# A change to a kernel

A Trainium2 kernel in Tile. Each change is traced through the code before it is run; then its result is given, and at the end why.

## The inputs

From the reference program:

~~~python
D_MODEL = 2048
BATCH = 1
SEQ = 256
DEPTH = 1
N_MIXERS = 3
N_HEADS = 16
HEAD_DIM = D_MODEL // N_HEADS
D_FF = 4 * D_MODEL
CONV_WIDTH = 31
MOBA_BLOCK = 256
MOBA_TOPK = 3
MOBA_Q_CHUNK = 16
FOX_Q_BLOCK = 128
NORM_EPS = 1e-6
NEG_INF = -1e30
LAYER_MIXERS = tuple(i % N_MIXERS for i in range(DEPTH))
N_CONV = LAYER_MIXERS.count(0)
N_MOBA = LAYER_MIXERS.count(1)
N_FOX = LAYER_MIXERS.count(2)
HEAD_DIM_2 = 128
N_HEADS_A = D_MODEL // 256
N_KV_A = max(1, N_HEADS_A // 4)
N_HEADS_B = D_MODEL // 256
GRID_W = 64
NA_ROWS = 8
NA_COLS = 16
Q_BLOCK = 128
ROPE_THETA = 10000.0
ROPE_AXIS_DIM = HEAD_DIM_2 // 2
D_FF_2 = -(-(8 * D_MODEL) // (3 * 256)) * 256
IN_SPLITS = (
    N_HEADS_A * HEAD_DIM_2,
    N_KV_A * HEAD_DIM_2,
    N_KV_A * HEAD_DIM_2,
    N_HEADS_B * HEAD_DIM_2,
    N_HEADS_B * HEAD_DIM_2,
    N_HEADS_B * HEAD_DIM_2,
    D_MODEL,
    D_MODEL,
)
D_IN = sum(IN_SPLITS)
_drawn_inputs = setup_inputs
def setup_inputs(seed=0):
    out = dict(first_inputs(seed))
    for name, value in second_inputs(seed + 1).items():
        if name != "x":
            out[name + "_2"] = value
    return out
def setup_inputs(seed=0):
    import zlib
    import numpy as np
    out = dict(_drawn_inputs(seed))
    spreads = {}
    factors = {'norm1_g': 4.596,
     'norm2_g': 3.33,
     'conv_b_in': 4.764,
     'conv_ln_g': 4.229,
     'conv_ln_b': 4.739,
     'conv_b_out': 2.927,
     'b_ada_2': 5.749,
     'norm1_w_2': 8.0,
     'q_norm_w_2': 8.0,
     'k_norm_w_2': 8.0,
     'nat_rpb_2': 51.242,
     'norm2_w_2': 6.909,
     'conv_dw_b': 3.667}
    for name, (base, spread) in spreads.items():
        noise = np.random.default_rng([zlib.crc32(name.encode()), seed]).standard_normal(out[name].shape)
        drawn = base * np.exp(spread * noise) if base else spread * noise
        out[name] = jnp.asarray(drawn.astype(out[name].dtype))
    for name, factor in factors.items():
        out[name] = (out[name] * factor).astype(out[name].dtype)
    return out
~~~

## The kernel

This version passes the check below. Parts that the changes do not touch are left out, as marked.

~~~python
import math
from contextlib import ExitStack, contextmanager
import numpy as np
import concourse.bass as bass
import concourse.tile as tile
from concourse import mybir
F32 = mybir.dt.float32
F32R = mybir.dt.float32r
AF = mybir.ActivationFunctionType
ALU = mybir.AluOpType
AX = mybir.AxisListType
P = 128
D = 2048
KB = D // P
S = 256
HD = 128
GRID_W = 64
NA_ROWS = 8
NA_COLS = 16
CONV_W = 31
D_FF = 8192
D_FF2 = 5632
EPS = 1e-6
SCALE = HD ** -0.5
FF_GROUPS = (16, 14, 14)
AHEAD = 1
CONV_PACE = 1.1
LN_STEPS = 6
WOUT_PACE = 1.2
MLP_PACE = 0.64
MERGE_PACE = 1.5
FFN_PACE = 0.18
QKV_PACE = 0.3
EARLY = 6
SLICES = 8
NATIVE = (8, 11, 14)
PE_CONV = (4, 10, 14, 15)
POOL_CONV = (1, 3, 5, 7, 9, 12)
NPROD = 8
NU = 7
PAD = 4
TAPS = 8
POOL_TAPS = 8
LAG = 2
RING = 6
QKV_ORDER = [8, 9, 10, 11, *range(8)] + [b + i for i in range(8) for b in (12, 20, 28)]
_VEC = [
    ("c", 16), ("c_2", 16), ("norm1_g", 16), ("norm2_g", 16), ("mod_b", 96),
    ("conv_b_in", 32), ("conv_dw_b", 16), ("conv_ln_g", 16), ("conv_ln_b", 16),
    ("conv_b_out", 16), ("norm1_w_2", 16), ("norm2_w_2", 16), ("b_ada_2", 96),
    ("final_w_2", 16), ("q_norm_w_2", 1), ("k_norm_w_2", 1), ("conv_dw_w", 16 * CONV_W),
    ("conv_pe_w", 32 * len(PE_CONV)),
]
VOFF = {}
_o = 0
for _n, _w in _VEC:
    VOFF[_n] = _o
    _o += _w
NVEC = _o
C_ID, C_COS, C_SIN, C_ROT, C_FLIP, C_MASK, C_REP, NCONST = 0, 128, 384, 640, 768, 896, 960, 992
class Builder:
    def __init__(self, ctx, tc, a):
        self.tc, self.nc, self.a = tc, tc.nc, a
        pool = lambda n, b, **k: ctx.enter_context(tc.tile_pool(name=n, bufs=b, **k))
        self.big = pool("big", 1)
        self.wp = pool("wp", 4)
        self.sp = pool("sp", 4)
        self.tp = pool("tp", 8)
        self.ps = pool("ps", 5, space=bass.MemoryType.PSUM)
        self.n = 0
# ... lines 71 to 73 left out
        self.between = None
        self.plan, self.ahead = self.weights(), []
    @contextmanager
    def in_order(self):
        block = self.nc.cur_bb.bb.instructions
        n = len(block)
        yield
        last = {}
        for i in block[n:]:
            if i.engine in last:
                self.tc.add_manual_dep(
                    i, last[i.engine],
                    mybir.DependencyInfo(mybir.DependencyClass.NoSync, mybir.DependencyReason.DATA),
                    reason="in_order")
            last[i.engine] = i.name
    def nm(self, s):
        self.n += 1
        return f"{s}_{self.n}"
    def t1(self, w=S):
        return self.tp.tile([P, w], F32, tag="t1", name=self.nm("t1"))
    def t2(self):
        return self.tp.tile([P, 2, S], F32, tag="t2", bufs=2, name=self.nm("t2"))
    def small(self, w=16):
        return self.tp.tile([P, w], F32, tag="sm", bufs=4, name=self.nm("sm"))
    def keep(self, shape, name):
        return self.big.tile(shape, F32, tag=name, name=name)
    def mmps(self):
        return self.ps.tile([P, 2 * S], F32, tag="mm", name=self.nm("mm"))
    def aux(self):
        return self.ps.tile([P, 2 * S], F32, tag="aux", bufs=3, name=self.nm("aux"))
    def vec(self, name, i=0, n=1):
        o = VOFF[name] + i
        return self.vecs[:, o:o + n]
    def split(self, hi, lo, src):
        self.nc.scalar.copy(hi, src)
        self.nc.vector.tensor_tensor(out=lo, in0=src, in1=hi, op=ALU.subtract)
    def weights(self):
        a = self.a
        out = []
        for j in range(EARLY, 16):
            out += [(a["conv_in"][16 + j], 16, j not in NATIVE), (a["conv_in"][j], 16)]
        out += [(a["conv_out"][j], 16) for j in range(16)]
        for g in range(4):
            out += [(a["w1"][g * 16 + j], 16) for j in range(16)]
            out += [(a["w2"][j][:, g * D:(g + 1) * D], 16) for j in range(16)]
        out += [(a["win"][b], 16) for b in QKV_ORDER]
        out += [(a["win"][b], 16) for b in (36, 52)]
        for j in range(16):
            if j < 15:
                out += [(a["win"][b + j + 1], 16) for b in (36, 52)]
            out.append((a["oab"][j], 16))
        out += [(a["wout"][j], 16) for j in range(16)]
        f0 = 0
        for n in FF_GROUPS:
            out += [((a["wg"] if j % 2 == 0 else a["wu"])[f0 + j // 2], 16) for j in range(2 * n)]
            out += [(a["wd"][j][:, f0 * P:(f0 + n) * P], n) for j in range(16)]
            f0 += n
        return out
    def take(self):
        while self.plan and len(self.ahead) <= AHEAD:
            self.ahead.append(self.load_w(*self.plan.pop(0)))
        return self.ahead.pop(0)
    def load_w(self, src, nk=16, parted=True):
        w = self.wp.tile([P, nk, P], F32, tag="wf", name=self.nm("wf"))
        self.nc.sync.dma_start(out=w, in_=src.rearrange("p (k c) -> p k c", c=P))
        if not parted:
            return w
        parts = []
        for k0 in range(0, nk, 8):
            n = min(8, nk - k0)
            wh = self.sp.tile([P, n, P], F32R, tag="wh", name=self.nm("wh"))
            wl = self.sp.tile([P, n, P], F32R, tag="wl", name=self.nm("wl"))
            self.nc.scalar.copy(wh, w[:, k0:k0 + n, :])
            if self.between:
                self.between()
            self.nc.vector.tensor_tensor(out=wl, in0=w[:, k0:k0 + n, :], in1=wh, op=ALU.subtract)
            parts.append((wh, wl))
        return parts
    def mm(self, ps, w, k, x, first, last):
        wh, wl = w[k // 8]
        h, l = wh[:, k % 8, :], wl[:, k % 8, :]
        full = x.rearrange("p a t -> p (a t)")
        def main():
            self.nc.tensor.matmul(ps, lhsT=h, rhs=full, start=first, stop=last, skip_group_check=True)
        def corr():
            self.nc.tensor.matmul(ps[:, :S], lhsT=l, rhs=x[:, 0, :], start=False, stop=False, skip_group_check=True)
        if last:
            corr()
            main()
        else:
            main()
            corr()
    def mm_one(self, w, x, nk):
        ps = self.mmps()
        for k in range(nk):
            wh, wl = w[k // 8]
            h, l = wh[:, k % 8, :], wl[:, k % 8, :]
            for i, (a, b) in enumerate(((h, 0), (h, 1), (l, 0))):
                self.nc.tensor.matmul(ps[:, :S], lhsT=a, rhs=x[:, k, b], start=(k == 0 and i == 0),
                                      stop=(k == nk - 1 and i == 2))
        return ps
    def mm_group(self, ws, x, ks, xs=None):
        xs = xs or ks
        pss = [self.mmps() for _ in ws]
        for i, (k, kx) in enumerate(zip(ks, xs)):
            for ps, w in zip(pss, ws):
                self.mm(ps, w, k, x[:, kx], i == 0, i == len(ks) - 1)
        return pss
    def linear(self, n, x, nk, evict, step=None, lead=3):
        j = 0
        while j < n:
            g = lead if j == 0 else 1
            g = min(g, n - j)
            ws = [self.take() for i in range(g)]
            pss = self.mm_group(ws, x, list(range(nk)))
            for i in range(g):
                evict(j + i, pss[i])
                if step:
                    step()
            j += g
    def total(self, ps, bias=None, out=None):
        nc = self.nc
        tb = self.t1()
        s = self.t1() if out is None else out
        if bias is None:
            nc.scalar.copy(tb, ps[:, S:])
        else:
            nc.scalar.activation(tb, ps[:, S:], AF.Identity, bias=bias)
        nc.vector.tensor_tensor(out=s, in0=ps[:, :S], in1=tb, op=ALU.add)
        return s
    def mod_part(self, src, part, cvec, bias, out):
        nc = self.nc
        H = D // 2
        red = self.small()
        for half in range(2):
            acc = self.wp.tile([P, H], F32, tag="acc", bufs=1, name=self.nm("acc"))
            c0 = part * D + half * H
            for k in range(0, KB, 2):
                w = self.wp.tile([P, 2, H], F32, tag="wf", name=self.nm("wm"))
                nc.sync.dma_start(out=w, in_=src[k * P:(k + 2) * P, c0:c0 + H].rearrange("(k p) c -> p k c", p=P))
                for i in range(2):
                    if k + i == 0:
                        nc.vector.tensor_scalar_mul(acc, w[:, 0], cvec[:, 0:1])
                    else:
                        nc.vector.scalar_tensor_tensor(out=acc, in0=w[:, i], scalar=cvec[:, k + i:k + i + 1], in1=acc,
                                                       op0=ALU.mult, op1=ALU.add)
                yield
            for g in range(2):
                tr = self.aux()
                for j in range(4):
                    nc.tensor.transpose(tr[:, j * P:(j + 1) * P], acc[:, (4 * g + j) * P:(4 * g + j + 1) * P],
                                        self.ident)
                nc.vector.tensor_reduce(out=red[:, 8 * half + 4 * g:8 * half + 4 * g + 4],
                                        in_=tr.rearrange("p (j k) -> p j k", k=P), op=ALU.add, axis=AX.X)
        nc.vector.tensor_add(out=out, in0=red, in1=bias)
        yield
    def mod_part_pe(self, src, part, cpad, bias, out):
        nc = self.nc
        row = self.aux()
        for k in range(KB):
            w = self.wp.tile([P, D], F32, tag="wf", name=self.nm("wm"))
            nc.sync.dma_start(out=w, in_=src[k * P:(k + 1) * P, part * D:(part + 1) * D])
            for j in range(4):
                nc.tensor.matmul(row[32 * j:32 * j + 32, :], lhsT=cpad[:, k], rhs=w[:, j * 512:(j + 1) * 512],
                                 start=(k == 0), stop=(k == KB - 1), skip_group_check=True)
            yield
        rows = self.t2().rearrange("p a t -> p (a t)")
        nc.scalar.copy(rows, row)
        tr = self.aux()
        for b in range(4):
            nc.tensor.transpose(tr[:, b * P:(b + 1) * P], rows[:, b * P:(b + 1) * P], self.ident)
        nc.vector.tensor_tensor(out=out.rearrange("p (j b) -> p j b", j=4),
                                in0=tr.rearrange("p (b j c) -> p j b c", b=4, j=4)[:, :, :, 0],
                                in1=bias.rearrange("p (j b) -> p j b", j=4), op=ALU.add)
        yield
    def run(self, gen):
        for _ in gen:
            pass
    def pace(self, rate, wait=0):
        self.rate, self.due = rate, -wait * rate
    def step(self, n=None):
        self.due += self.rate if n is None else n
        while self.due >= 1 and self.jobs:
            self.due -= 1
            while self.jobs:
                try:
                    next(self.jobs[0])
                    break
                except StopIteration:
                    self.jobs.pop(0)
        if not self.jobs:
            self.due = 0.0
    def flush(self):
        while self.jobs:
            self.step(1)
    def advance(self):
        for g in list(self.stages):
            try:
                next(g)
            except StopIteration:
                self.stages.remove(g)
    def rstd(self, ps, out=None):
        nc = self.nc
        v, y, t = self.t1(), self.t1(), self.t1()
        nc.scalar.activation(y, ps, AF.Abs_reciprocal_sqrt, bias=self.eps)
        nc.vector.tensor_scalar_add(v, ps, EPS)
        nc.vector.tensor_tensor(out=t, in0=y, in1=y, op=ALU.mult)
        nc.vector.scalar_tensor_tensor(out=t, in0=t, scalar=-0.5, in1=v, op0=ALU.mult, op1=ALU.mult)
        r = self.t1() if out is None else out
        nc.vector.scalar_tensor_tensor(out=r, in0=t, scalar=1.5, in1=y, op0=ALU.add, op1=ALU.mult)
        return r
    def warm_rsqrt(self, src):
        d = self.small(1)
        self.nc.scalar.activation(d, src, AF.Abs_reciprocal_sqrt, scale=0.0, bias=self.eps)
    def square_sum(self, ps, src, j):
        nc = self.nc
        if j == 0:
            self.sqs = self.tp.tile([P, S], F32, tag="sqs", bufs=1, name=self.nm("sqs"))
            nc.scalar.activation(self.sqs, src, AF.Square)
            return
        sq = self.t1()
        nc.scalar.activation(sq, src, AF.Square)
        if j < KB - 1:
            nc.vector.tensor_tensor(out=self.sqs, in0=self.sqs, in1=sq, op=ALU.add)
        if j == KB - 2:
            nc.tensor.matmul(ps, lhsT=self.ones_d, rhs=self.sqs, start=True, stop=False)
        if j == KB - 1:
            nc.tensor.matmul(ps, lhsT=self.ones_d, rhs=sq, start=False, stop=True)
    def sq_into(self, ps, src, first, last, ones=None):
        sq = self.t1()
        self.nc.scalar.activation(sq, src, AF.Square)
        self.nc.tensor.matmul(ps, lhsT=self.ones_d if ones is None else ones, rhs=sq, start=first, stop=last)
    def norm_to(self, dst, ps, a, b):
        nc = self.nc
        r = self.rstd(ps)
        for kb in range(KB):
            h = self.t1()
            nc.vector.scalar_tensor_tensor(out=h, in0=self.x[:, kb], scalar=a[:, kb:kb + 1], in1=r,
                                           op0=ALU.mult, op1=ALU.mult)
            nc.scalar.activation(dst[:, kb, 0], h, AF.Identity, bias=b[:, kb:kb + 1])
            nc.vector.scalar_tensor_tensor(out=dst[:, kb, 1], in0=h, scalar=b[:, kb:kb + 1], in1=dst[:, kb, 0],
                                           op0=ALU.add, op1=ALU.subtract)
    def gain(self, name, sc, g):
        t = self.keep([P, 16], name)
        self.nc.vector.scalar_tensor_tensor(out=t, in0=sc, scalar=1.0, in1=g, op0=ALU.add, op1=ALU.mult)
        return t
    def actHL(self, tag):
        return self.big.tile([P, KB, 2, S], F32R, tag=tag, name=self.nm(tag))
    def head_norm_rope(self, q, w):
        nc = self.nc
        ps = self.aux()
# ... lines 325 to 335 left out
    def tokens_first(self, v, out):
        nc = self.nc
        tr = self.aux()
        for kb in range(2):
            nc.tensor.transpose(tr[:, kb * P:(kb + 1) * P], v[:, kb * P:(kb + 1) * P], self.ident)
        nc.scalar.copy(out, tr[:, :S])
    def attend(self, q, k, v, dst, bias=None):
# ... lines 343 to 369 left out
        for kb in range(2):
# ... lines 371 to 376 left out
        for kb in range(2):
            nc.tensor.matmul(o[:, :S], lhsT=v[:, kb * P:(kb + 1) * P], rhs=pt[:, kb], start=(kb == 0), stop=(kb == 1))
        self.split(dst[:, 0], dst[:, 1], o[:, :S])
    def build(self):
        nc, a = self.nc, self.a
        pinned = ExitStack()
        pinned.enter_context(self.in_order())
        vecs = self.vecs = self.keep([P, NVEC], "vecs")
        const = self.keep([P, NCONST], "const")
# ... lines 386 to 393 left out
        mask = const[:, C_MASK:C_MASK + GRID_W]
        self.ones_d = self.keep([P, P], "ones_d")
        nc.vector.memset(self.ones_d, 1.0 / D)
        self.eps = self.keep([P, 1], "eps")
        nc.vector.memset(self.eps, EPS)
# ... lines 399 to 411 left out
        def mod_job_pe(i):
            return self.mod_part_pe(a["mod_w"], i - 2, cpad, self.vec("mod_b", i * 16, 16), mod(0, i))
        def mod_job(b, i):
            return self.mod_part(a["mod_w"] if b == 0 else a["w_ada"], i if b else i - 2, sc[:, b * 16:(b + 1) * 16],
                                 self.vec("mod_b" if b == 0 else "b_ada_2", i * 16, 16), mod(b, i))
        SH1, SC1, G1, SH2, SC2, G2 = range(6)
        front = self.big.tile([P, 2 * KB * S], F32, tag="uHL", name="front")
# ... lines 419 to 421 left out
        slots = self.big.tile([P, 4, D], F32, tag="m", name="slots")
        ring = [slots[:, n] for n in range(4)]
        ring += [front[:, KB * S + n * D:KB * S + (n + 1) * D] for n in range(RING - 4)]
        KS = KB // SLICES
        W = KS * P
        def load_mod(n):
            if n < 4 * SLICES:
                nc.sync.dma_start(out=ring[n % RING], in_=a["mod_a"][n // 4, n % 4])
        def load_early(s):
            out = []
            for c0, n in ((0, 8), (8, 4)):
                w = self.wp.tile([P, n * W], F32, tag="wf", name=self.nm("we"))
                nc.sync.dma_start(out=w, in_=a["cin0"][s][:, c0 * W:(c0 + n) * W])
                out += [w[:, q * W:(q + 4) * W] for q in range(0, n, 4)]
            return out
        def mod_slice(s):
            row = self.aux()
            for g in range(4):
                for i in range(4):
                    nc.tensor.matmul(row[32 * i:32 * i + 32, :], lhsT=cpad[:, 4 * g + i],
                                     rhs=ring[(4 * s + g) % RING][:, i * 512:(i + 1) * 512], start=(g == 0),
                                     stop=(g == 3), skip_group_check=True)
                load_mod(4 * s + g + RING)
            rows = self.t2().rearrange("p a t -> p (a t)")
            nc.scalar.copy(rows, row)
            return rows
        def scaled(s):
            for kb in range(s * KS, (s + 1) * KS):
                nc.vector.tensor_tensor(out=xn[:, kb], in0=x[:, kb], in1=r, op=ALU.mult)
        def h_slice(s, rows):
            tr = self.aux()
            for b in range(4):
                nc.tensor.matmul(tr[:, b:b + 1], lhsT=rows[:, b * P:(b + 1) * P], rhs=sel, start=(b == 0),
                                 stop=(b == 3), skip_group_check=True)
            k0 = s * KS
            scl, shf, av = mod(0, SC1)[:, k0:k0 + KS], mod(0, SH1)[:, k0:k0 + KS], a1[:, k0:k0 + KS]
            nc.vector.tensor_tensor(out=scl, in0=tr[:, :KS], in1=self.vec("mod_b", SC1 * 16 + k0, KS), op=ALU.add)
            nc.vector.scalar_tensor_tensor(out=av, in0=scl, scalar=1.0, in1=self.vec("norm1_g", k0, KS),
                                           op0=ALU.add, op1=ALU.mult)
            nc.vector.tensor_tensor(out=shf, in0=tr[:, KS:2 * KS], in1=self.vec("mod_b", SH1 * 16 + k0, KS),
                                    op=ALU.add)
            for kb in range(k0, k0 + KS):
                nc.scalar.activation(xn[:, kb], xn[:, kb], AF.Identity, scale=a1[:, kb:kb + 1],
                                     bias=mod(0, SH1)[:, kb:kb + 1])
                self.split(h[:, kb, 0], h[:, kb, 1], xn[:, kb])
        def split_early(w):
            wh = self.sp.tile([P, 4, KS, P], F32R, tag="wh", name=self.nm("wh"))
            wl = self.sp.tile([P, 4, KS, P], F32R, tag="wl", name=self.nm("wl"))
            self.split(wh.rearrange("p c k n -> p (c k n)"), wl.rearrange("p c k n -> p (c k n)"), w)
            return wh, wl
        def early(s, q, part, cs=range(4)):
            wh, wl = part
            for c in cs:
                i, half = divmod(4 * q + c, 2)
                dst = pairs[i][:, half * S:(half + 1) * S]
                for kk in range(KS):
                    k = s * KS + kk
                    for n, (w, b) in enumerate(((wh, 0), (wh, 1), (wl, 0))):
                        nc.tensor.matmul(dst, lhsT=w[:, c, kk], rhs=h[:, k, b],
                                         start=(k == 0 and n == 0 and half == 0),
                                         stop=(k == KB - 1 and n == 2 and half == 1), skip_group_check=True)
        pairs = [self.mmps() for i in range(EARLY - 1)] + [self.aux()]
        for n in range(4):
            load_mod(n)
        we = load_early(0)
        nc.sync.dma_start(out=const[:, :late_c], in_=a["const"][:, :late_c])
        we1 = load_early(1)
        for n in range(4, RING):
            load_mod(n)
        st = self.aux()
        for kb in range(KB):
            self.square_sum(st[:, :S], x[:, kb], kb)
        r = self.rstd(st[:, :S], out=self.tp.tile([P, S], F32, tag="rs", bufs=1, name="rs"))
        scaled(0)
        rows = mod_slice(0)
        parts = [split_early(we[0])]
        h_slice(0, rows)
        parts += [split_early(we[1]), split_early(we[2])]
        scaled(1)
        wait = []
        queues = {"dve": [], "pool": [], "pe": []}
        live = {}
        clock = [0]
        late, summed = [], []
        def into_mean(now):
            for due, i in [t for t in late if t[0] <= now]:
                late.remove((due, i))
                nc.tensor.matmul(mean[:, :S], lhsT=self.ones_d, rhs=co[:, i], start=not summed,
                                 stop=(len(summed) == KB - 1))
                summed.append(i)
        def tap(i, j):
            return self.vec("conv_dw_w", i * CONV_W + j)
        def done(i):
            late.append((clock[0] + LAG, i))
            del live[i % NU]
        def conv_pe(i, u):
            n = PE_CONV.index(i)
            wd, rep = wdiag[:, n % 2], reps[:, n % 2]
            wt = self.vec("conv_pe_w", 32 * n, 32)
            nc.vector.tensor_tensor(out=wd.rearrange("p (g c) -> p g c", c=32),
                                    in0=const[:, C_REP:C_REP + 32].unsqueeze(1).to_broadcast([P, 32, 32]),
                                    in1=wt.unsqueeze(2).to_broadcast([P, 32, 32]), op=ALU.mult)
            yield
            for gg in range(0, 4, 2):
                ps = self.mmps()
                for g in (gg, gg + 1):
                    for j in range(4):
                        nc.tensor.matmul(ps[32 * j:32 * j + 32, (g - gg) * S:(g - gg + 1) * S],
                                         lhsT=self.ident[:, 32 * g:32 * g + 32], rhs=u[:, PAD - j:PAD - j + S],
                                         start=(g == gg), stop=(g == gg + 1), skip_group_check=True)
                nc.scalar.copy(rep[:, gg * S:(gg + 2) * S], ps)
            yield
            acc = self.mmps()
            for q in range(8):
                for g in range(4):
                    w = wd[:, (8 * g + q) * 32:(8 * g + q + 1) * 32]
                    nc.tensor.matmul(acc[32 * g:32 * g + 32, 4 * q:S], lhsT=w,
                                     rhs=rep[:, g * S:(g + 1) * S - 4 * q], start=(q == 0), stop=(q == 7),
                                     skip_group_check=True)
            nc.scalar.activation(co[:, i], acc[:, :S], AF.Identity, bias=self.vec("conv_dw_b", i))
            done(i)
            yield
        def conv_pool(i, u):
            dst = co[:, i]
            nc.scalar.activation(dst, u[:, PAD:], AF.Identity, scale=tap(i, CONV_W - 1),
                                 bias=self.vec("conv_dw_b", i))
            for j in range(CONV_W - 2, -1, -1):
                s = CONV_W - 1 - j
                pr = prods[:, j % NPROD, :S - s]
                nc.scalar.activation(pr, u[:, PAD:PAD + S - s], AF.Identity, scale=tap(i, j))
                nc.gpsimd.tensor_tensor(out=dst[:, s:], in0=dst[:, s:], in1=pr, op=ALU.add)
                if j == 0:
                    done(i)
                yield
        def conv_dve(i, u):
            acc = self.mmps()[:, :S]
            nc.vector.tensor_scalar_mul(acc, u[:, PAD:], tap(i, CONV_W - 1))
            for j in range(CONV_W - 2, -1, -1):
                s = CONV_W - 1 - j
                nc.vector.scalar_tensor_tensor(out=acc[:, s:], in0=u[:, PAD:PAD + S - s], scalar=tap(i, j),
                                               in1=acc[:, s:], op0=ALU.mult, op1=ALU.add)
                if j == 0:
                    nc.scalar.activation(co[:, i], acc, AF.Identity, bias=self.vec("conv_dw_b", i))
                    done(i)
                yield
        def taps(**n):
            for name, count in n.items():
                q = queues[name]
                while q and count:
                    try:
                        next(q[0])
                        count -= 1
                    except StopIteration:
                        q.pop(0)
        def glu(i, a_ps, sg):
            while i % NU in live:
                taps(**{live[i % NU]: 1})
            u = us[:, i % NU]
            nc.vector.scalar_tensor_tensor(out=u[:, PAD:], in0=a_ps, scalar=self.vec("conv_b_in", i), in1=sg,
                                           op0=ALU.add, op1=ALU.mult)
            kind = "pe" if i in PE_CONV else "pool" if i in POOL_CONV else "dve"
            live[i % NU] = kind
            queues[kind].append({"pe": conv_pe, "pool": conv_pool, "dve": conv_dve}[kind](i, u))
        def early_glu(i):
            sg = self.t1()
            nc.scalar.activation(sg, pairs[i][:, :S], AF.Sigmoid, bias=self.vec("conv_b_in", i + 16))
            glu(i, pairs[i][:, S:], sg)
        for s in range(SLICES):
            more = s + 1 < SLICES
            early(s, 0, parts[0])
            if s + 2 < SLICES:
                we2 = load_early(s + 2)
# ... lines 594 to 596 left out
            if more:
                nxt = [split_early(we1[0]), split_early(we1[1])]
                rows = mod_slice(s + 1)
                early(s, 1, parts[1], (0, 1))
                h_slice(s + 1, rows)
                early(s, 1, parts[1], (2, 3))
                early(s, 2, parts[2])
                if s + 2 < SLICES:
                    scaled(s + 2)
                nxt.append(split_early(we1[2]))
                parts, we1 = nxt, we2
            else:
                room = self.big.tile([P, KB * S + NU * (PAD + S) + 8 * S], F32, tag="m", name="room")
                co = room[:, :KB * S].rearrange("p (k t) -> p k t", t=S)
                d0 = KB * S
                us = room[:, d0:d0 + NU * (PAD + S)].rearrange("p (n t) -> p n t", t=PAD + S)
                reps = room[:, d0 + NU * (PAD + S):].rearrange("p (n t) -> p n t", t=4 * S)
                d0 = KB * S
                prods = front[:, d0:d0 + NPROD * S].rearrange("p (n t) -> p n t", t=S)
                wdiag = front[:, d0 + NPROD * S:].rearrange("p (n t) -> p n t", t=4 * S)
                nc.vector.memset(us[:, :, :PAD], 0.0)
                early_glu(0)
                early_glu(1)
                early(s, 1, parts[1])
                early_glu(2)
                early_glu(3)
                early(s, 2, parts[2])
                w = self.take()
                early_glu(4)
                early_glu(5)
        self.jobs = [mod_job_pe(i) for i in (G1, SC2, SH2)]
        self.pace(CONV_PACE)
        mean = self.aux()
        self.between = lambda: taps(dve=2)
        def turn():
            clock[0] += 1
            self.step()
            taps(dve=TAPS - 4, pool=POOL_TAPS, pe=1)
            into_mean(clock[0])
        for i in range(EARLY, KB):
            sg = self.t1()
            if i in NATIVE:
                ps = self.mmps()
                for k in range(KB):
                    nc.tensor.matmul(ps[:, :S], lhsT=w[:, k], rhs=xn[:, k], start=(k == 0), stop=(k == KB - 1))
            else:
                ps = self.mm_one(w, h, KB)
            w = self.take()
            turn()
            nc.scalar.activation(sg, ps[:, :S], AF.Sigmoid, bias=self.vec("conv_b_in", i + 16))
            ps = self.mm_one(w, h, KB)
            if i < KB - 1:
                w = self.take()
            turn()
            glu(i, ps[:, :S], sg)
        self.between = None
        while any(queues.values()):
            clock[0] += 1
            taps(pe=1, dve=6, pool=4)
            into_mean(clock[0])
        into_mean(1 << 20)
        self.warm_rsqrt(sg[:, 0:1])
        while len(self.jobs) > 2:
            self.step(1)
        var = self.aux()
        mn = self.t1()
        nc.scalar.copy(mn, mean[:, :S])
        for kb in range(KB):
            (nc.gpsimd if kb % 8 in (2, 5, 7) else nc.vector).tensor_tensor(
                out=co[:, kb], in0=co[:, kb], in1=mn, op=ALU.subtract)
            self.sq_into(var[:, :S], co[:, kb], kb == 0, kb == KB - 1)
            if kb % 2:
                self.step(LN_STEPS / 8)
        r = self.rstd(var[:, :S])
        pinned.close()
        self.pace(WOUT_PACE)
        s = self.actHL("uHL")
        for kb in range(KB):
            nc.vector.tensor_tensor(out=co[:, kb], in0=co[:, kb], in1=r, op=ALU.mult)
            t = self.t1()
            nc.scalar.activation(t, co[:, kb], AF.Silu, scale=self.vec("conv_ln_g", kb),
                                 bias=self.vec("conv_ln_b", kb))
            self.split(s[:, kb, 0], s[:, kb, 1], t)
        def residual(j, ps, g, stat=None, part=None):
            if stat is not None and j == KB - 1:
                src = x[:, j]
                if part is not None:
                    src = part[:, j]
                    nc.vector.scalar_tensor_tensor(out=src, in0=src, scalar=g[:, j:j + 1], in1=x[:, j],
                                                   op0=ALU.mult, op1=ALU.add)
                t = self.t1()
                nc.vector.scalar_tensor_tensor(out=t, in0=ps[:, S:], scalar=g[:, j:j + 1], in1=src,
                                               op0=ALU.mult, op1=ALU.add)
                nc.vector.scalar_tensor_tensor(out=x[:, j], in0=ps[:, :S], scalar=g[:, j:j + 1], in1=t,
                                               op0=ALU.mult, op1=ALU.add)
                self.square_sum(stat, x[:, j], j)
                return
            t = self.total(ps)
            if part is not None:
                nc.vector.tensor_tensor(out=t, in0=t, in1=part[:, j], op=ALU.add)
            nc.vector.scalar_tensor_tensor(out=x[:, j], in0=t, scalar=g[:, j:j + 1], in1=x[:, j],
                                           op0=ALU.mult, op1=ALU.add)
            if stat is not None:
                self.square_sum(stat, x[:, j], j)
        def partial(j, ps, part, first):
            if first:
                self.total(ps, out=part[:, j])
            else:
                t = self.total(ps)
                nc.vector.tensor_tensor(out=part[:, j], in0=part[:, j], in1=t, op=ALU.add)
        g1 = self.keep([P, 16], "g1")
        nc.vector.tensor_scalar_add(g1, mod(0, G1), 1.0)
        st = self.aux()
        for j in range(16):
            ps = self.mm_one(self.take(), s, KB)
            t = self.t1()
            nc.scalar.activation(t, ps[:, :S], AF.Identity, bias=self.vec("conv_b_out", j))
            nc.vector.scalar_tensor_tensor(out=x[:, j], in0=t, scalar=g1[:, j:j + 1], in1=x[:, j],
                                           op0=ALU.mult, op1=ALU.add)
            self.square_sum(st[:, :S], x[:, j], j)
            self.step()
        self.flush()
        a2 = self.gain("a2", mod(0, SC2), self.vec("norm2_g", 0, 16))
        h = self.actHL("hHL")
        self.norm_to(h, st[:, :S], a2, mod(0, SH2))
        self.flush()
        self.jobs = [mod_job(0, G2)] + [mod_job(1, i) for i in (SC1, SH1, G1)]
        self.pace(MLP_PACE, 4)
        g2 = self.keep([P, 16], "g2")
        st = self.aux()
        ya = self.big.tile([P, KB, S], F32, tag="m", name="ya1")
        for g in range(4):
            u = self.actHL("uHL")
            def ev_up(j, ps, u=u):
                t, r, v = self.total(ps), self.t1(), self.t1()
                nc.scalar.activation(r, t, AF.Relu)
                nc.scalar.activation(v, r, AF.Square)
                self.split(u[:, j, 0], u[:, j, 1], v)
            self.linear(16, h, KB, ev_up, step=self.step,
                        lead=3 if g == 0 else 1)
            if g < 3:
                self.linear(16, u, KB, lambda j, ps, g=g: partial(j, ps, ya, g == 0), step=self.step, lead=1)
            else:
                self.flush()
                nc.vector.tensor_scalar_add(g2, mod(0, G2), 1.0)
                self.linear(16, u, KB, lambda j, ps: residual(j, ps, g2, st[:, :S], ya), lead=1)
        self.flush()
        a3 = self.gain("a3", mod(1, SC1), self.vec("norm1_w_2", 0, 16))
        h = self.actHL("hHL")
        self.norm_to(h, st[:, :S], a3, mod(1, SH1))
        NB = 8 * 6 * GRID_W
        att = self.big.tile([P, NB + 19 * S], F32, tag="m", name="att")
# ... lines 749 to 753 left out
        def build_bias():
            for hh in range(8):
                raw = self.t2().rearrange("p a t -> p (a t)")[:, :6 * GRID_W]
                for rl in range(2):
                    src = bass.AP(tensor=rpb.tensor, offset=(hh * 15 + 5 - rl) * 127, ap=[[1, 64], [127, 6], [1, 64]])
                    nc.sync.dma_start(out=raw[rl * 64:(rl + 1) * 64].rearrange("p (i c) -> p i c", i=6), in_=src)
                yield
                ps = self.aux()
                nc.tensor.matmul(ps[:, :6 * GRID_W], lhsT=self.flip, rhs=raw, start=True, stop=True)
                nc.vector.tensor_tensor(out=bias[:, hh], in0=ps[:, :6 * GRID_W].rearrange("p (i c) -> p i c", i=6),
                                        in1=mask.unsqueeze(1).to_broadcast([P, 6, GRID_W]), op=ALU.add)
        y = self.actHL("uHL")
        self.stages = [build_bias()]
        def value(t, out):
            self.tokens_first(t, out)
            yield
        def gqa(i):
            yield from self.attend(qg[:, i], kv[:, i // 4], kv[:, 2 + i // 4], y[:, i])
        def nat(t, i):
            v = vr[:, i % 3]
            self.tokens_first(t, v)
            bb = bias[:, i].rearrange("p i c -> p (i c)")
            yield from self.attend(qk[:, i % 2, 0], qk[:, i % 2, 1], v, y[:, 8 + i],
                                   bias=(bb[:, 2 * GRID_W:6 * GRID_W], bb[:, :4 * GRID_W]))
        def ev_qkv(j, ps):
            blk = QKV_ORDER[j]
            new = None
            if blk < 10:
                t = qg[:, blk] if blk < 8 else kv[:, blk - 8]
                self.total(ps, out=t)
                new = self.head_norm_rope(t, self.vec("q_norm_w_2" if blk < 8 else "k_norm_w_2"))
            elif blk < 12:
                new = value(self.total(ps), kv[:, blk - 8])
            elif blk < 28:
                n, i = (blk - 12) // 8, (blk - 12) % 8
                self.total(ps, out=qk[:, i % 2, n])
                if n:
                    new = gqa(i)
            else:
                new = nat(self.total(ps), blk - 28)
            self.advance()
            if new is not None:
                self.stages.append(new)
        self.jobs = [mod_job(1, SC2), mod_job(1, SH2)]
        self.pace(QKV_PACE)
        self.linear(len(QKV_ORDER), h, KB, ev_qkv, step=self.step)
        m = self.actHL("m")
        def gates(j):
            out = []
            for b in (36 + j, 52 + j):
                g = self.t1()
                nc.scalar.activation(g, self.total(self.mm_group([self.take()], h, list(range(16)))[0]),
                                     AF.Sigmoid)
                out.append(g)
                self.advance()
            return out
        nxt = gates(0)
        for j in range(16):
            sa, sb = nxt
            if j < 15:
                nxt = gates(j + 1)
            while self.stages:
                self.advance()
            w = self.take()
            oa = self.total(self.mm_group([w], y, list(range(8)))[0])
            nc.vector.tensor_tensor(out=sa, in0=sa, in1=oa, op=ALU.mult)
            ob = self.total(self.mm_group([w], y, list(range(8, 16)))[0])
            nc.vector.tensor_tensor(out=sb, in0=sb, in1=ob, op=ALU.mult)
            nc.vector.tensor_tensor(out=sa, in0=sa, in1=sb, op=ALU.add)
            self.split(m[:, j, 0], m[:, j, 1], sa)
            self.step(MERGE_PACE)
        self.flush()
        self.warm_rsqrt(sb[:, 0:1])
        st = self.aux()
        self.linear(16, m, KB,
                    lambda j, ps: residual(j, ps, mod(1, G1), st[:, :S]), lead=1)
# ... lines 830 to 833 left out
        self.pace(FFN_PACE, 4)
        st = self.aux()
        ya = self.big.tile([P, KB, S], F32, tag="m", name="ya2")
        f0 = 0
        for gi, n in enumerate(FF_GROUPS):
            u = self.actHL("uHL")
            tmp = {}
            def ev_ff(j, ps, u=u, tmp=tmp):
                t = self.total(ps)
                if j % 2 == 0:
                    g = self.t1()
                    nc.scalar.activation(g, t, AF.Silu)
                    tmp[j] = g
                else:
                    g = tmp.pop(j - 1)
                    v = self.t1()
                    nc.vector.tensor_tensor(out=v, in0=t, in1=g, op=ALU.mult)
                    self.split(u[:, j // 2, 0], u[:, j // 2, 1], v)
# ... lines 852 to 858 left out
                def ev_last(j, ps):
                    residual(j, ps, mod(1, G2), st[:, :S], ya)
                    if j < KB - 1:
                        nc.scalar.activation(ya[:, j], x[:, j], AF.Identity, scale=self.vec("final_w_2", j))
# ... lines 863 to 866 left out
        k0 = 0
# ... lines 868 to 876 left out
def _constants():
# ... lines 878 to 894 left out
    c[:, C_REP:C_REP + 32] = np.tile(np.eye(32, dtype=f), (4, 1))
    c[:, C_MASK:C_MASK + GRID_W] = np.where((kc >= cs) & (kc < cs + NA_COLS), 0.0, -1e30)
    return c
def _blocks(w):
    k, n = w.shape
    return np.ascontiguousarray(w.reshape(k // P, P, n // P, P).transpose(2, 1, 0, 3)).reshape(n // P, P, k)
def _slices(w):
    n = D // SLICES
    v = w[:, :2 * D].reshape(4, 4, P, 2, SLICES, n)[:, :, :, ::-1]
    return np.ascontiguousarray(v.transpose(4, 0, 2, 1, 3, 5)).reshape(SLICES, 4, P, 8 * n)
def _early(blocks):
    order = [b + i for i in range(EARLY) for b in (KB, 0)]
    v = blocks[order].reshape(2 * EARLY, P, SLICES, KB // SLICES, P)
    return np.ascontiguousarray(v.transpose(2, 1, 0, 3, 4)).reshape(SLICES, P, -1)
def _packed_taps(w, b):
    v = np.pad(w[::-1, b * P:(b + 1) * P], ((0, 1), (0, 0)))
    return np.ascontiguousarray(v.reshape(8, 4, 4, 32).transpose(1, 3, 2, 0)).reshape(P, 32)
# ... lines 912 to 944 left out
def kernel(**inputs):
# ... lines 946 to 950 left out
    for name, arr in arrays.items():
        a[name] = nc.dram_tensor(f"in_{name}_dram", arr.shape, mybir.dt.from_np(arr.dtype), kind="ExternalInput").ap()
    a["out"] = nc.dram_tensor("out_0_dram", (P, KB * S), F32, kind="ExternalOutput").ap()
# ... lines 954 to 959 left out
~~~

## The check

Each version is built for the chip and then run in the instruction-level simulator with its race detector on. The run must end, and the outputs must be finite and agree with the reference within bounds. A version can fail by a data race, a semaphore race, a deadlock, NaN or inf, wrong values, a read of memory that it has not written, or a refusal by the build. The simulator fills memory that was never written with NaN and refuses most reads of bytes that still belong to an earlier tile. Tile gives a tile its slot at its first write; tiles of one tag take their slots in the order in which the code first writes them, while other ready work may be reordered; a deadlock over slots is found when the kernel is built. The race detector takes semaphore waits and drains, with what follows from them, as order. Queue order serves between TensorE's matmuls and transposes, except in the row-tile case below; on another engine it does not order a compute instruction's write after an earlier compute instruction's read, whatever the distance. It also counts as data races, when nothing orders them, two engines on one PSUM bank and 32-partition quadrant, reads included; two matmuls from different row tiles of one tiling mode into one bank and quadrant; and two Pool instructions in which different Q7 cores both read or both write the same 16 partitions, the cores being counted from each operand's start partition. A wait on an engine's compute instruction covers its earlier compute instructions. Most reads of SBUF or PSUM bytes last written under another tensor's name are refused, padding included.

## Change 1, to the kernel above

~~~diff
--- before.py
+++ after.py
@@ -25,7 +25,8 @@
 FF_GROUPS = (16, 14, 14)
 AHEAD = 1
 CONV_PACE = 1.1
-LN_STEPS = 6
+FILL = 6
+PILOT = 8
 WOUT_PACE = 1.2
 MLP_PACE = 0.64
 MERGE_PACE = 1.5
@@ -34,13 +35,13 @@
 EARLY = 6
 SLICES = 8
 NATIVE = (8, 11, 14)
-PE_CONV = (4, 10, 14, 15)
+PE_CONV = (4, 14, 15)
 POOL_CONV = (1, 3, 5, 7, 9, 12)
 NPROD = 8
 NU = 7
 PAD = 4
-TAPS = 8
-POOL_TAPS = 8
+TAPS = 10
+POOL_TAPS = 9
 LAG = 2
 RING = 6
 QKV_ORDER = [8, 9, 10, 11, *range(8)] + [b + i for i in range(8) for b in (12, 20, 28)]
@@ -112,7 +113,7 @@
         out = []
         for j in range(EARLY, 16):
             out += [(a["conv_in"][16 + j], 16, j not in NATIVE), (a["conv_in"][j], 16)]
-        out += [(a["conv_out"][j], 16) for j in range(16)]
+        out += [(a["conv_out"][j], 16, j >= 3) for j in range(16)]
         for g in range(4):
             out += [(a["w1"][g * 16 + j], 16) for j in range(16)]
             out += [(a["w2"][j][:, g * D:(g + 1) * D], 16) for j in range(16)]
@@ -129,10 +130,12 @@
             out += [(a["wd"][j][:, f0 * P:(f0 + n) * P], n) for j in range(16)]
             f0 += n
         return out
-    def take(self):
-        while self.plan and len(self.ahead) <= AHEAD:
+    def take(self, ahead=AHEAD):
+        self.ask(ahead + 1)
+        return self.ahead.pop(0)
+    def ask(self, n):
+        while self.plan and len(self.ahead) < n:
             self.ahead.append(self.load_w(*self.plan.pop(0)))
-        return self.ahead.pop(0)
     def load_w(self, src, nk=16, parted=True):
         w = self.wp.tile([P, nk, P], F32, tag="wf", name=self.nm("wf"))
         self.nc.sync.dma_start(out=w, in_=src.rearrange("p (k c) -> p k c", c=P))
@@ -502,13 +505,29 @@
         queues = {"dve": [], "pool": [], "pe": []}
         live = {}
         clock = [0]
-        late, summed = [], []
+        late, summed, squares, centred = [], [], [], [0, 0]
         def into_mean(now):
             for due, i in [t for t in late if t[0] <= now]:
                 late.remove((due, i))
                 nc.tensor.matmul(mean[:, :S], lhsT=self.ones_d, rhs=co[:, i], start=not summed,
-                                 stop=(len(summed) == KB - 1))
+                                 stop=(len(summed) == KB - 1), skip_group_check=True)
                 summed.append(i)
+                if len(summed) == PILOT:
+                    nc.scalar.activation(pilot, mean[:, :S], AF.Identity, scale=float(KB) / PILOT)
+        def centre():
+            if len(summed) < PILOT or centred[1] == len(summed):
+                return
+            i = summed[centred[1]]
+            centred[1] += 1
+            nc.vector.tensor_tensor(out=co[:, i], in0=co[:, i], in1=pilot, op=ALU.subtract)
+            sq = self.t1()
+            nc.scalar.activation(sq, co[:, i], AF.Square)
+            squares.append(sq)
+        def into_var():
+            while squares:
+                centred[0] += 1
+                nc.tensor.matmul(var[:, :S], lhsT=self.ones_d, rhs=squares.pop(0), start=False,
+                                 stop=(centred[0] == KB), skip_group_check=True)
         def tap(i, j):
             return self.vec("conv_dw_w", i * CONV_W + j)
         def done(i):
@@ -626,13 +645,18 @@
                 early_glu(5)
         self.jobs = [mod_job_pe(i) for i in (G1, SC2, SH2)]
         self.pace(CONV_PACE)
-        mean = self.aux()
+        both = self.aux()
+        mean, var = both[:, :S], both[:, S:]
+        pilot = self.tp.tile([P, S], F32, tag="rs", bufs=1, name="pilot")
         self.between = lambda: taps(dve=2)
         def turn():
             clock[0] += 1
             self.step()
+            into_var()
             taps(dve=TAPS - 4, pool=POOL_TAPS, pe=1)
             into_mean(clock[0])
+            centre()
+            centre()
         for i in range(EARLY, KB):
             sg = self.t1()
             if i in NATIVE:
@@ -648,35 +672,68 @@
             if i < KB - 1:
                 w = self.take()
             turn()
+            if i == KB - 1:
+                first = [self.take(ahead=0)]
             glu(i, ps[:, :S], sg)
         self.between = None
         while any(queues.values()):
             clock[0] += 1
             taps(pe=1, dve=6, pool=4)
+            self.step(1)
             into_mean(clock[0])
+            into_var()
+            centre()
+            centre()
         into_mean(1 << 20)
         self.warm_rsqrt(sg[:, 0:1])
+        while centred[0] < KB:
+            into_var()
+            centre()
+            centre()
+        dm = self.t1()
+        nc.vector.scalar_tensor_tensor(out=dm, in0=pilot, scalar=-1.0, in1=mean, op0=ALU.mult, op1=ALU.add)
+        d2 = self.t1()
+        nc.vector.tensor_tensor(out=d2, in0=dm, in1=dm, op=ALU.mult)
+        v = self.t1()
+        nc.vector.tensor_tensor(out=v, in0=var, in1=d2, op=ALU.subtract)
+        self.step(FILL)
         while len(self.jobs) > 2:
             self.step(1)
-        var = self.aux()
-        mn = self.t1()
-        nc.scalar.copy(mn, mean[:, :S])
+        r = self.rstd(v)
         for kb in range(KB):
-            (nc.gpsimd if kb % 8 in (2, 5, 7) else nc.vector).tensor_tensor(
-                out=co[:, kb], in0=co[:, kb], in1=mn, op=ALU.subtract)
-            self.sq_into(var[:, :S], co[:, kb], kb == 0, kb == KB - 1)
-            if kb % 2:
-                self.step(LN_STEPS / 8)
-        r = self.rstd(var[:, :S])
-        pinned.close()
+            (nc.gpsimd if kb >= 10 else nc.vector).tensor_tensor(out=co[:, kb], in0=co[:, kb], in1=dm,
+                                                                 op=ALU.subtract)
         self.pace(WOUT_PACE)
         s = self.actHL("uHL")
+        def half(w, k0):
+            wh = self.sp.tile([P, 8, P], F32R, tag="wh", name=self.nm("wh"))
+            wl = self.sp.tile([P, 8, P], F32R, tag="wl", name=self.nm("wl"))
+            self.split(wh, wl, w[:, k0:k0 + 8, :])
+            return wh, wl
+        ws = first + [self.take(), self.take(ahead=0)]
+        parts = [half(ws[0], 0), half(ws[1], 0), half(ws[2], 0), half(ws[0], 8)]
+        pss = [self.mmps() for i in range(3)]
+        def product(i, part, k):
+            h, l = part[0][:, k % 8, :], part[1][:, k % 8, :]
+            for n, (w, b) in enumerate(((h, 0), (h, 1), (l, 0))):
+                nc.tensor.matmul(pss[i][:, :S], lhsT=w, rhs=s[:, k, b], start=(k == 0 and n == 0),
+                                 stop=(k == KB - 1 and n == 2))
         for kb in range(KB):
             nc.vector.tensor_tensor(out=co[:, kb], in0=co[:, kb], in1=r, op=ALU.mult)
             t = self.t1()
             nc.scalar.activation(t, co[:, kb], AF.Silu, scale=self.vec("conv_ln_g", kb),
                                  bias=self.vec("conv_ln_b", kb))
             self.split(s[:, kb, 0], s[:, kb, 1], t)
+            if kb < 8:
+                for i in range(3):
+                    product(i, parts[i], kb)
+            else:
+                product(0, parts[3], kb)
+                if kb == 9:
+                    parts += [half(ws[1], 8), half(ws[2], 8)]
+                for k in {9: (), 10: (8, 9), 11: (10, 11)}.get(kb, (kb,) if kb > 11 else ()):
+                    for i in (1, 2):
+                        product(i, parts[3 + i], k)
         def residual(j, ps, g, stat=None, part=None):
             if stat is not None and j == KB - 1:
                 src = x[:, j]
@@ -708,13 +765,17 @@
         nc.vector.tensor_scalar_add(g1, mod(0, G1), 1.0)
         st = self.aux()
         for j in range(16):
-            ps = self.mm_one(self.take(), s, KB)
+            ps = pss[j] if j < 3 else self.mm_one(self.take(), s, KB)
             t = self.t1()
             nc.scalar.activation(t, ps[:, :S], AF.Identity, bias=self.vec("conv_b_out", j))
             nc.vector.scalar_tensor_tensor(out=x[:, j], in0=t, scalar=g1[:, j:j + 1], in1=x[:, j],
                                            op0=ALU.mult, op1=ALU.add)
             self.square_sum(st[:, :S], x[:, j], j)
             self.step()
+            if j == 0:
+                self.ask(1)
+            if j == 2:
+                pinned.close()
         self.flush()
         a2 = self.gain("a2", mod(0, SC2), self.vec("norm2_g", 0, 16))
         h = self.actHL("hHL")
~~~

### Trace

1. Hunks in order.
- `LN_STEPS` goes; `FILL = 6` and `PILOT = 8` come. `PE_CONV` becomes (4, 14, 15), so block 10 moves to `conv_dve` and `NVEC` shrinks by 32. `TAPS` is 10 and `POOL_TAPS` 9.
- `weights()`: conv_out blocks 0 to 2 are loaded unparted. `take(ahead)` and `ask(n)` replace the old `take`.
- `into_mean` also writes `pilot` (tag rs). `centre` changes `co` and makes a t1 tile. `into_var` adds into `var`.
- `mean` and `var` are the halves of one aux bank, `both`. `turn` and the drain loop call the new helpers, and `first` takes conv_out 0.
- The tail computes `dm`, `d2`, `v` and `r`. `co` loses `dm` on Vector and Pool.
- `half`, `parts`, `pss` and `product` interleave three output blocks with the Silu loop (tags wf, wh, wl, mm).
- The j loop uses `pss[j]` for j < 3, asks at j = 0 and closes `pinned` at j = 2.

2. Shared bank: can a start flag in one half destroy the other's sum? `mean` has `start=not summed`, true only for its first matmul. `var` always has `start=False`. The Trainium skill (PSUM) says first_mm clears the written bits of the whole 2 KiB bank over the written quadrants; both outputs span 128 partitions. So the first mean matmul clears bits for columns 0..511. The first `var` matmul needs a square, which needs `pilot`, which needs eight mean matmuls. It therefore finds clear bits and overwrites; the next 15 add. No second start touches the bank, so there is no stale seed.

3. Do two engines meet in that bank? `nc.scalar.activation(pilot, mean[:, :S], ...)` comes after matmul 8 and before matmul 9, which writes the same columns, so read-after-write and write-after-read dependences hold it on both sides. Any `var` matmul depends on `pilot` through `centre`. At the end, `dm` and `v` are Vector reads that follow all 32 matmuls: `dm` waits for the last mean write, and bank-level tracking orders it against `var` too. Each of these Vector instructions has a single PSUM input, which is legal.

4. Arithmetic. `ones_d` is 1/2048. Eight blocks sum to (sum over 1024)/2048; times 16/8 that is the mean p of those 1024 channels. `co` becomes c - p, and `var` is E[(c-p)^2]. `dm` = -p + mean, and `v` = `var` - `dm`^2, the true variance. Subtracting `dm` gives c - mean. Is any block centred before its mean contribution? `centre` takes `i = summed[centred[1]]`, and `summed` is appended after the matmul, so the update is a tracked write-after-read. Cancellation is mild because p averages half the channels.

5. Counting. `centre` returns if fewer than 8 are summed or `centred[1] == len(summed)`. After `any(queues.values())` ends, all 16 blocks have called `done`, and `into_mean(1 << 20)` takes the rest. Then `while centred[0] < KB` issues a pair of squares per trip and `into_var` consumes them. At 16 the last matmul has `stop` true, and the trailing `centre` calls return. No endless loop: while `centred[0]` is below 16, either `squares` or uncentred blocks remain.

6. t1 slots (8). At most two squares are pending, because `into_var` precedes each pair of `centre` calls. `sg` of i = 15 stays live to `warm_rsqrt` over many squares. Does that block? Slots come from a free pool, not strict rotation; `norm_to` likewise keeps `r` over sixteen `h` tiles. In the tail `dm`, `d2`, `v` plus rstd's four make at most seven. Enough.

7. `pilot` under tag rs, bufs 1. The earlier `r` is last read by `scaled(7)`, called at s = 5. `pilot` is first written once eight blocks are summed, much later. Its readers are the `centre` calls and `dm`; its writer precedes them by the `len(summed) < PILOT` guard.

8. Weight order. At i = 15 the second-product `take()` pops conv_in 15 and loads conv_out 0, leaving ahead = [out0]. `take(ahead=0)` calls `ask(1)`, loads nothing and pops out0. Then `self.take()` loads out1 and out2 and pops out1; `take(ahead=0)` pops out2. All three are raw [P,16,P] tiles by `j >= 3` false. At j = 0 `ask(1)` loads out3 parted; j = 3 pops it.

9. wf slots (4) under pinned order. In the drain loop out0 holds one and each `self.step(1)` uses a wm tile whose four matmuls follow at once. Later out0, out1 and out2 hold three, and the fourth belongs to a wm tile already consumed. No `step` runs in the Silu loop. By j = 0 all six halves are split, so all raw tiles are free.

10. wh and wl slots (4 each). `parts` starts with four, which is the whole pool; conv_in 15's pieces have had their matmuls. At kb = 9 two more halves are needed. parts[0..2] are last read at kb = 7, emitted before, and those matmuls need only s[:, 0..7]. The pinned ACT and DVE streams therefore wait only on earlier work. No cycle. At j = 0 `ask` needs two: parts 3 to 5 have last reads at kb = 15, before it.

11. Coverage of k. Output 0 gets 0..7 from parts[0] and 8..15 from parts[3]. Outputs 1 and 2 get 0..7; kb 8 gives (), 9 (), 10 (8, 9), 11 (10, 11), then 12..15 singly, from parts[4] and parts[5]. Start is at k = 0, n = 0; stop at k = 15, n = 2. Each `s[:, k]` is written before its product. Three mm banks out of five, distinct, and the conv accumulators are finished. The F32R operands match `mm_one`.

12. aux (3): `both`, a job's `row` and `tr`. `st` is first written at j = 14, long after `both` is released by `v`. Fits.

13. `s` takes tag uHL from `front`. All reads of `xn`, `prods` and `wdiag` lie before, since the queues are drained. Is Pool legal on kb >= 10? `co` and `dm` are SBUF over the same 128 partitions, so each core keeps its own 16.

14. `PE_CONV` indices are 0, 1, 0 for `wdiag` and `reps`; the reuse is tracked. The packing in `_layout` is left out, while `_VEC` follows `len(PE_CONV)`. Block 10 has its taps in `conv_dw_w`, which covers 16 blocks. `while len(self.jobs) > 2` still completes G1 before `g1`, and `flush` completes the others.

15. Weighing. No fault stands. The riskiest access is the first `start=False` write to `var` in the bank it shares with `mean`; `start=not summed` together with the `len(summed) < PILOT` guard closes it. Next is the full wh pool at kb = 9, closed by the kb < 8 products. What remains uncertain is a check around the mid-group read, for which `skip_group_check=True` is set. The forecast is a pass.

Verdict before the run: it passes the check (chance of passing: 84 in 100).

### Result

The version passed the check.

## Why change 1 passed

A near version deadlocked:

~~~text
DeadlockException: Deadlock detected!
Tile wf_272_2874 (needed by I-2875, InstDMACopy from kernel.py::141) is waiting for a slot of tag 'wf' of pool 'wp' (bufs=4); all of that tag's slots are held by wf_242_2598, wf_253_2706, wf_263_2775, wm_270_2793.
Tile t1_240_2548 (needed by I-2656, InstActivation from kernel.py::666) is waiting for a slot of tag 't1' of pool 'tp' (bufs=8); all of that tag's slots are held by t1_244_2633, t1_245_2636, t1_246_2639, t1_247_2642, t1_248_2645, t1_249_2648, t1_250_2651, t1_251_2654.
If the tiles on a line above must be live at the same time, raise bufs= for their tag or give some of them another tag.
[cut]
~~~

From that version to this one:

~~~diff
--- before.py
+++ after.py
@@ -506,5 +506,5 @@
         live = {}
         clock = [0]
-        late, summed, squares, centred = [], [], [], [0]
+        late, summed, squares, centred = [], [], [], [0, 0]
         def into_mean(now):
             for due, i in [t for t in late if t[0] <= now]:
@@ -515,8 +515,9 @@
                 if len(summed) == PILOT:
                     nc.scalar.activation(pilot, mean[:, :S], AF.Identity, scale=float(KB) / PILOT)
-                if len(summed) >= PILOT:
-                    for b in summed if len(summed) == PILOT else [i]:
-                        centre(b)
-        def centre(i):
+        def centre():
+            if len(summed) < PILOT or centred[1] == len(summed):
+                return
+            i = summed[centred[1]]
+            centred[1] += 1
             nc.vector.tensor_tensor(out=co[:, i], in0=co[:, i], in1=pilot, op=ALU.subtract)
             sq = self.t1()
@@ -652,6 +653,9 @@
             clock[0] += 1
             self.step()
+            into_var()
             taps(dve=TAPS - 4, pool=POOL_TAPS, pe=1)
             into_mean(clock[0])
+            centre()
+            centre()
         for i in range(EARLY, KB):
             sg = self.t1()
@@ -679,7 +683,12 @@
             into_mean(clock[0])
             into_var()
+            centre()
+            centre()
         into_mean(1 << 20)
         self.warm_rsqrt(sg[:, 0:1])
-        into_var()
+        while centred[0] < KB:
+            into_var()
+            centre()
+            centre()
         dm = self.t1()
         nc.vector.scalar_tensor_tensor(out=dm, in0=pilot, scalar=-1.0, in1=mean, op0=ALU.mult, op1=ALU.add)
~~~

It holds because the squares never pile up in the eight `t1` slots. The place most likely to break is the moment the eighth block enters `mean`: the pilot exists and eight blocks can be centred at once. In this version `centre()` takes one block, a turn calls it twice, and `turn` runs `into_var()` before those calls. At most two squares are pending, and `sg`, first written after `turn()`, finds a slot.

The near version ran `for b in summed if len(summed) == PILOT else [i]: centre(b)` inside `into_mean`, making eight squares, and its `turn` had no `into_var()`. Their only readers, the `var` matmuls, came in the drain loop, after the `sg` activation in the code. The message shows this: t1_240, needed by an activation, waits while t1_244 to t1_251 hold all eight slots. From its number and place t1_240 is likely `sg`. The activation waits for squares whose readers come later in the pinned order. The `wf` line is likely a consequence: the DMA waits on weight tiles whose work is stuck behind.

The deciding rule is the code's `bufs` of 8 for `t1`, which the message confirms, together with the pinned order of `in_order`, which the message does not name. Separately, `start=not summed` with `start=False` for `var` keeps the shared bank right, by the Trainium skill on PSUM.

On a chip. No chip run of this version is shown, and a pass in the simulator leaves that open.

The trace in hindsight. The forecast was right. Step 6 decided it: it counts at most two pending squares because `into_var` precedes each pair of `centre` calls, the very point on which the near version deadlocked. Step 5 adds that the closing loop ends. The last step ranked the shared PSUM bank as the riskiest access and the `wh` pool next, while the `t1` slots were where a close variant broke. The result settles for this simulator the doubt left about the read in the middle of the group. Step 14 left the packing in `_layout` unseen; the run shows agreement with the reference.

To carry over. When a change queues temporary tiles for readers issued later under a pinned order, count how many are live at the largest burst, here the moment a threshold releases a backlog, and check that their readers are issued before any first write of that tag that would find all its slots held.
